# Retuned fp32r block kernel: conditioning-vector broadcast through the PE, wider use of doubled units, reordered norm/FFN start, and a new output stage

A Trainium2 kernel in Tile, reviewed for correctness before it was run.

## The reference

~~~python
import jax
import jax.numpy as jnp
from jax import lax
import numpy as np
D_MODEL = 2048
BATCH = 1
SEQ = 512
DEPTH = 1
HEAD_DIM = 128
SB_HEADS = 8
DSA_HEADS = 8
IDX_HEADS = 16
IDX_DIM = 64
TOPK_MAX = 256
D_FF = 5632
CONV_WIDTH = 3
Q_BLOCK = 128
ROPE_THETA = 10000.0
NORM_EPS = 1e-6
N_MOD = 6
SB_WIDTH = SB_HEADS * HEAD_DIM
DSA_WIDTH = DSA_HEADS * HEAD_DIM
IDX_Q_WIDTH = IDX_HEADS * IDX_DIM
IN_SPLIT_SIZES = (SB_WIDTH, SB_WIDTH, SB_WIDTH, DSA_WIDTH, DSA_WIDTH, DSA_WIDTH,
                  IDX_Q_WIDTH, IDX_DIM, IDX_HEADS, D_MODEL, D_MODEL)
IN_WIDTH = 3 * SB_WIDTH + 3 * DSA_WIDTH + IDX_Q_WIDTH + IDX_DIM + IDX_HEADS + 2 * D_MODEL
kernel_name = "hybrid_stickbreak_dsa_convffn_adaln"
def rmsnorm(x, g):
    xf = x.astype(jnp.float32)
    r = xf * lax.rsqrt(jnp.mean(xf * xf, axis=-1, keepdims=True) + NORM_EPS)
    return (r * g.astype(jnp.float32)).astype(x.dtype)
def rope(t, pos):
    d = t.shape[-1]
    inv_freq = 1.0 / (ROPE_THETA ** (jnp.arange(0, d, 2, dtype=jnp.float32) / d))
    ang = pos.astype(jnp.float32)[..., None] * inv_freq
    cos = jnp.cos(ang)[:, :, None, :]
    sin = jnp.sin(ang)[:, :, None, :]
    tf = t.astype(jnp.float32)
    t1, t2 = tf[..., : d // 2], tf[..., d // 2:]
    return jnp.concatenate([t1 * cos - t2 * sin, t2 * cos + t1 * sin], axis=-1).astype(t.dtype)
def stick_breaking_attention(q, k, v):
    B, S, H, dh = q.shape
    nb = S // Q_BLOCK
    scale = dh ** -0.5
    kpos = jnp.arange(S)
    qb = q.reshape(B, nb, Q_BLOCK, H, dh).transpose(1, 0, 2, 3, 4)
    def block(args):
        q_blk, start = args
        z = jnp.einsum('bqhd,bkhd->bhqk', q_blk, k,
                       preferred_element_type=jnp.float32) * scale
        qpos = start + jnp.arange(Q_BLOCK)
        past = (kpos[None, :] < qpos[:, None])[None, None]
        log1m = jnp.where(past, -jax.nn.softplus(z), 0.0)
        after = lax.cumsum(log1m, axis=3, reverse=True) - log1m
        w = jnp.where(past, jnp.exp(jax.nn.log_sigmoid(z) + after), 0.0)
        return jnp.einsum('bhqk,bkhd->bqhd', w.astype(v.dtype), v)
    starts = jnp.arange(nb, dtype=jnp.int32) * Q_BLOCK
    out = lax.map(block, (qb, starts))
    return out.transpose(1, 0, 2, 3, 4).reshape(B, S, H, dh)
def dsa_attention(q, k, v, qi, ki, wi):
    B, S, H, dh = q.shape
    nb = S // Q_BLOCK
    topk = min(TOPK_MAX, S // 4)
    kpos = jnp.arange(S)
    starts = jnp.arange(nb, dtype=jnp.int32) * Q_BLOCK
    def per_seq(args):
        q_s, k_s, v_s, qi_s, ki_s, wi_s = args
        q_blocks = q_s.reshape(nb, Q_BLOCK, H, dh)
        qi_blocks = qi_s.reshape(nb, Q_BLOCK, IDX_HEADS, IDX_DIM)
        wi_blocks = wi_s.reshape(nb, Q_BLOCK, IDX_HEADS)
        def block(bargs):
            q_b, qi_b, wi_b, start = bargs
            qpos = start + jnp.arange(Q_BLOCK)
            dots = jnp.einsum('qhi,ki->qhk', qi_b, ki_s,
                              preferred_element_type=jnp.float32) * (IDX_DIM ** -0.5)
            score = jnp.einsum('qh,qhk->qk', wi_b.astype(jnp.float32),
                               jax.nn.relu(dots)) * (IDX_HEADS ** -0.5)
            visible = kpos[None, :] <= qpos[:, None]
            score = jnp.where(visible, score, -jnp.inf)
            _, idx = lax.top_k(score, topk)
            k_sel = k_s[idx]
            v_sel = v_s[idx]
            logits = jnp.einsum('qhd,qkhd->qhk', q_b, k_sel,
                                preferred_element_type=jnp.float32) * (dh ** -0.5)
            valid = (idx <= qpos[:, None])[:, None, :]
            p = jax.nn.softmax(jnp.where(valid, logits, -jnp.inf), axis=-1)
            return jnp.einsum('qhk,qkhd->qhd', p.astype(v_s.dtype), v_sel)
        out = lax.map(block, (q_blocks, qi_blocks, wi_blocks, starts))
        return out.reshape(S, H, dh)
    return lax.map(per_seq, (q, k, v, qi, ki, wi))
def mixer(h, pos, w_in, w_a, w_b, w_o):
    B, S, _ = h.shape
    proj = h @ w_in
    offsets = [int(o) for o in np.cumsum(IN_SPLIT_SIZES)[:-1]]
    q_a, k_a, v_a, q_b, k_b, v_b, qi, ki, wi, g_a, g_b = jnp.split(proj, offsets, axis=-1)
    y_a = stick_breaking_attention(q_a.reshape(B, S, SB_HEADS, HEAD_DIM),
                                   k_a.reshape(B, S, SB_HEADS, HEAD_DIM),
                                   v_a.reshape(B, S, SB_HEADS, HEAD_DIM))
    y_a = y_a.reshape(B, S, SB_WIDTH) @ w_a
    y_b = dsa_attention(rope(q_b.reshape(B, S, DSA_HEADS, HEAD_DIM), pos),
                        rope(k_b.reshape(B, S, DSA_HEADS, HEAD_DIM), pos),
                        v_b.reshape(B, S, DSA_HEADS, HEAD_DIM),
                        rope(qi.reshape(B, S, IDX_HEADS, IDX_DIM), pos),
                        rope(ki[:, :, None, :], pos)[:, :, 0, :],
                        wi)
    y_b = y_b.reshape(B, S, DSA_WIDTH) @ w_b
    merged = jax.nn.sigmoid(g_a) * y_a + jax.nn.sigmoid(g_b) * y_b
    return merged @ w_o
def conv_ffn(h, w_up, conv_w, conv_b, w_down):
    u = h @ w_up
    S = u.shape[1]
    up = jnp.pad(u, ((0, 0), (CONV_WIDTH - 1, 0), (0, 0)))
    u = conv_b + sum(conv_w[i] * up[:, i:i + S] for i in range(CONV_WIDTH))
    a, b = jnp.split(u, 2, axis=-1)
    return (jax.nn.silu(a) * b) @ w_down
def setup_inputs(seed: int = 0) -> dict:
    key = jax.random.key(seed)
    ks = jax.random.split(key, 16)
    f32 = jnp.float32
    def nrm(k, shape, scale):
        return jax.random.normal(k, shape, f32) * scale
    x = nrm(ks[0], (BATCH, SEQ, D_MODEL), 1.0)
    c = nrm(ks[1], (BATCH, D_MODEL), 1.0)
    offset = jax.random.randint(ks[2], (BATCH, 1), 0, 4096, dtype=jnp.int32)
    positions = offset + jnp.arange(SEQ, dtype=jnp.int32)[None, :]
    w_in = nrm(ks[3], (DEPTH, D_MODEL, IN_WIDTH), D_MODEL ** -0.5)
    w_a = nrm(ks[4], (DEPTH, SB_WIDTH, D_MODEL), SB_WIDTH ** -0.5)
    w_b = nrm(ks[5], (DEPTH, DSA_WIDTH, D_MODEL), DSA_WIDTH ** -0.5)
    w_o = nrm(ks[6], (DEPTH, D_MODEL, D_MODEL), D_MODEL ** -0.5)
    w_ada = nrm(ks[7], (DEPTH, D_MODEL, N_MOD * D_MODEL), 0.1 * D_MODEL ** -0.5)
    b_ada = nrm(ks[8], (DEPTH, N_MOD * D_MODEL), 0.01)
    g_mix = 1.0 + nrm(ks[9], (DEPTH, D_MODEL), 0.02)
    g_ffn = 1.0 + nrm(ks[10], (DEPTH, D_MODEL), 0.02)
    w_up = nrm(ks[11], (DEPTH, D_MODEL, 2 * D_FF), D_MODEL ** -0.5)
    conv_w = nrm(ks[12], (DEPTH, CONV_WIDTH, 2 * D_FF), CONV_WIDTH ** -0.5)
    conv_b = nrm(ks[13], (DEPTH, 2 * D_FF), 0.01)
    w_down = nrm(ks[14], (DEPTH, D_FF, D_MODEL), D_FF ** -0.5)
    g_final = 1.0 + nrm(ks[15], (D_MODEL,), 0.02)
    return {"x": x, "c": c, "positions": positions, "w_in": w_in, "w_a": w_a, "w_b": w_b,
            "w_o": w_o, "w_ada": w_ada, "b_ada": b_ada, "g_mix": g_mix, "g_ffn": g_ffn,
            "w_up": w_up, "conv_w": conv_w, "conv_b": conv_b, "w_down": w_down,
            "g_final": g_final}
def reference(x, c, positions, w_in, w_a, w_b, w_o, w_ada, b_ada, g_mix, g_ffn,
              w_up, conv_w, conv_b, w_down, g_final):
    c_act = jax.nn.silu(c)
    for layer in range(DEPTH):
        mod = c_act @ w_ada[layer] + b_ada[layer]
        sh1, sc1, gt1, sh2, sc2, gt2 = jnp.split(mod[:, None, :], N_MOD, axis=-1)
        h = rmsnorm(x, g_mix[layer]) * (1 + sc1) + sh1
        x = x + (1 + gt1) * mixer(h, positions, w_in[layer], w_a[layer], w_b[layer], w_o[layer])
        h = rmsnorm(x, g_ffn[layer]) * (1 + sc2) + sh2
        x = x + (1 + gt2) * conv_ffn(h, w_up[layer], conv_w[layer], conv_b[layer], w_down[layer])
    return rmsnorm(x, g_final)
_drawn_inputs = setup_inputs
def setup_inputs(seed=0):
    import zlib
    import numpy as np
    out = dict(_drawn_inputs(seed))
    spreads = {}
    factors = {'b_ada': 3.272, 'g_mix': 3.894, 'g_ffn': 3.973, 'conv_b': 7.941, 'g_final': 2.749}
    for name, (base, spread) in spreads.items():
        noise = np.random.default_rng([zlib.crc32(name.encode()), seed]).standard_normal(out[name].shape)
        drawn = base * np.exp(spread * noise) if base else spread * noise
        out[name] = jnp.asarray(drawn.astype(out[name].dtype))
    for name, factor in factors.items():
        out[name] = (out[name] * factor).astype(out[name].dtype)
    return out
~~~

## The kernel before

This version passed the check below.

Parts that the change does not touch are left out, as marked.

~~~python
from contextlib import ExitStack, contextmanager
from fractions import Fraction
import numpy as np
import concourse.bass as bass
import concourse.tile as tile
from concourse import mybir
from concourse._compat import with_exitstack
F32 = mybir.dt.float32
F32R = mybir.dt.float32r
BF16 = mybir.dt.bfloat16
I32 = mybir.dt.int32
AF = mybir.ActivationFunctionType
ALU = mybir.AluOpType
PSUM = bass.MemoryType.PSUM
P = 128
D = 2048
S = 512
KT = D // P
HD = 128
NH = 8
IDXH = 16
IDXD = 64
TOPK = 128
NQB = S // P
FF = 5632
NJ = FF // P
HALF = S // 2
FIRST = 6
MID = 16
LAST = NJ - FIRST - MID
NQ = 7
NU = 3
LAG = 1
DOUBLE = range(4, 22)
K_ORDER = list(range(1, KT, 2)) + list(range(0, KT, 2))
PAIRS = 31
RAW = 9
URGENT = 150
EPS = 1e-6
NEG = -1.0e30
UNSEEN = -3.0e38
TAKEN = -3.3e38
INV_FREQ = [
# ... lines 44 to 54 left out
FREQ_ORDER = list(range(0, 64, 2)) + list(range(1, 64, 2))
def _turn_parts():
    pi = Fraction(314159265358979323846264338327950288419716939937510, 10**50)
    f = 1 / (2 * pi)
    parts, rest = [], f
    for bits in (14, 26, 38):
        q = Fraction(int(rest * 2**bits), 2**bits)
        parts.append(q)
        rest -= q
    f0, f1, f2 = parts
    return [float(v) for v in (f0, f1, f2, rest, f1 + f2 + rest, f2 + rest, f)]
@with_exitstack
def block_kernel(ctx: ExitStack, tc: tile.TileContext, A: dict, out: bass.AP):
    nc = tc.nc
    sb = ctx.enter_context(tc.tile_pool(name="sb", bufs=1))
    pp = ctx.enter_context(tc.tile_pool(name="pp", bufs=1, space=PSUM))
    dr = ctx.enter_context(tc.tile_pool(name="dr", bufs=1, space=bass.MemoryType.DRAM))
    counter = [0]
    def nm(s):
        counter[0] += 1
        return f"{s}_{counter[0]}"
    def t2k(tag, bufs, dt=F32, w=S):
        return sb.tile([P, w], dt, tag=tag, bufs=bufs, name=nm(tag))
    def wide(dt=F32):
        return t2k("F", PAIRS, dt, 2 * S)
    def narrow():
        return t2k("raw", RAW, w=2 * S)[:, :S]
    spare, homes = {}, {}
    def slot(key):
        if key in spare:
            return spare.pop(key)[:, S:]
        spare[key] = wide()
        homes.setdefault(key, []).append(spare[key])
        return spare[key][:, :S]
    def acc():
        return pp.tile([P, S], F32, tag="acc", bufs=3, name=nm("acc"))
    def att():
        return pp.tile([P, S], F32, tag="att", bufs=4, name=nm("att"))
    def outs():
        return pp.tile([P, S], F32, tag="outs", bufs=1, name=nm("outs"))
    mm = nc.tensor.matmul
    act = nc.scalar.activation
    tt = nc.vector.tensor_tensor
    ts = nc.vector.tensor_scalar
    stt = nc.vector.scalar_tensor_tensor
    const = sb.tile([P, 5, P], F32, tag="const", name="const")
    ident, ones, negones, negtri, causal = (const[:, i, :] for i in range(5))
    vec = sb.tile([P, 96 + 3 * KT], F32, tag="vec", name="vec")
    nc.scalar.dma_start(vec, A["vecs"])
    b_ada = vec[:, :96]
    g_mix, g_ffn, g_fin = (vec[:, 96 + i * KT : 96 + (i + 1) * KT] for i in range(3))
    mask = sb.tile([P, 2, P], BF16, tag="mask", name="mask")
    cw = sb.tile([P, 2 * NJ, 4], F32, tag="cw", name="cw")
    eps = sb.tile([P, 1], F32, tag="eps", name="eps")
    nc.vector.memset(eps, EPS)
    def load(src, w=1024):
        raw = t2k("raw", RAW, w=w)
        nc.sync.dma_start(raw, src)
        return raw
    def parts(raw, w=1024):
        wh = t2k("wh", 3, F32R, w)
        act(wh, raw, AF.Copy)
        wl = t2k("wl", 3, F32R, w)
        tt(wl, raw, wh.bitcast(F32), ALU.subtract)
        return wh, wl
    def prep(src, w=1024):
        return parts(load(src, w), w)
    def mm3(ps, lhs, rhs, first, last, check=True):
        (ah, al), (bh, bl) = lhs[:2], rhs[:2]
        mm(ps, ah, bh, start=first, stop=False, skip_group_check=not check)
        mm(ps, ah, bl, start=False, stop=False, skip_group_check=not check)
        return mm(ps, al, bh, start=False, stop=last, skip_group_check=not check)
    def cols(w, k, n=P):
        return tuple(x[:, k * n : (k + 1) * n] for x in w[:2])
    def proj(ps, chunks, rhs, per=8):
        if not isinstance(chunks, list):
            chunks = [chunks[c] for c in range(chunks.shape[0])]
        n = len(chunks) * per
        for c, src in enumerate(chunks):
            w = prep(src)
            for k in range(per):
                i = c * per + k
                mm3(ps, cols(w, k), rhs[i], i == 0, i == n - 1)
    pins = {}
    def split_room():
        t = wide(F32R)
        return t[:, :S], t[:, S:], t.rearrange("p (s t) -> p s t", s=2)
    def split(src, to=None):
        hi, lo, both = to or split_room()
        pins["hi"] = act(hi, src, AF.Copy)
        tt(lo, src, hi.bitcast(F32), ALU.subtract)
        return hi, lo, both
    def halves(t):
        return [tuple(x[..., i * HALF : (i + 1) * HALF] for x in t) for i in range(2)]
    def blocks(t, n):
        return t.rearrange("p (n t) -> p n t", n=n)
    def two_rooms():
        t = wide(F32R)
        return [(t[:, i * S : i * S + HALF], t[:, i * S + HALF : (i + 1) * S], t[:, i * S : (i + 1) * S]) for i in range(2)], t
    def split_blocks(src):
        rooms, t = two_rooms()
        t = t.rearrange("p (n s t) -> p n s t", n=2, s=2)
        hi, lo = t[:, :, 0], t[:, :, 1]
        src = blocks(src, 2)
        pins["hi"] = act(hi, src, AF.Copy)
        tt(lo, src, hi.bitcast(F32), ALU.subtract)
        return rooms, hi, lo
    def form_1(f, b):
        t = t2k("ta", 2)
        tt(blocks(t, 2), blocks(b, 4)[:, 1::2], blocks(b, 4)[:, :2], ALU.subtract)
        (f["T1"], f["T3"]), *_ = split_blocks(t)
        return t
# ... lines 167 to 182 left out
    def temp(tag):
        return sb.tile([P, 10 * P], F32, tag="soft", name=nm("soft"))[:, : 2 * S] if tag == "soft" else wide()
    def unit(src, f, between=lambda *_: None, late=None, double=True, fresh=False, tag="soft"):
# ... lines 186 to 190 left out
        W = S if double else HALF
        r1, r2, r3 = (bank()[:, :W] for _ in range(3))
        def product(ps, a, name, first, pairs=None):
            pairs = list(pairs or range(n))
            if not double:
# ... lines 196 to 208 left out
        def copied(ps, tag):
            t = t2k(tag, 2) if tag else narrow()
            return t[:, :W], act(t[:, :W], ps, AF.Copy)
        def total(o, parts):
            return tt(o, parts[..., :HALF], parts[..., HALF:], ALU.add)
        def part(o, ps, t):
            if not double:
                return tt(o, ps, t, ALU.add)
# ... lines 217 to 227 left out
        if late:
# ... lines 229 to 233 left out
            p5, last = copied(r3, "ta")
            between(0, last, last_v)
            tt(s, s, a11, ALU.subtract)
            product(r2, parts(s, w), "T2", False)
            u2, last = copied(r2, None)
            c = wide()
            c1, c2 = c[:, :S], c[:, S:]
            steps = late(c1, c2)
            tt(s, a12, s, ALU.subtract)
            tt(a11, a11, a21, ALU.subtract)
            product(r3, parts(s, w), "B22", False)
            b21 = parts(a11, w), parts(a12, w)
            part(c1[:, HALF:], r3, u2)
            next(steps)
            product(r2, b21[0], "T3", False)
            t4 = parts(a22, w)
            next(steps)
            part(c2[:, HALF:], r2, p5)
            next(steps)
            product(r1, b21[1], "B21", True)
            part(c1[:, :HALF], r1, p1)
            next(steps)
            at = n - n // 3 - 1
            with behind(product(r2, t4, "T4", False, range(at))):
                last = next(steps)
            with behind(last):
                product(r2, t4, "T4", False, range(at, n))
            folded(c2[:, :HALF], r2)
            return c1, c2
        def ahead(a):
            with tc.high_priority(URGENT):
                return parts(a, w)
        def summed(o, a, b, op):
            with tc.high_priority(URGENT):
                return tt(o, a, b, op)
        def seed(r):
            with tc.high_priority(URGENT):
                act(r, r2, AF.Copy)
        r4 = (att() if odd_unit else outs())[:, :W]
        if fresh:
            x = f[0]["B11"]
            for r in (r1, r4):
                mm(r[:, :HALF], x[0][:, :P], x[0], start=True, stop=False, skip_group_check=True)
                if double:
                    mm(r[:, HALF:], x[0][:, :P], x[0], start=False, stop=True, skip_group_check=True)
        product(r2, ahead(a11), "B11", True)
        seed(r1)
        s = t2k("raw", RAW, w=w)
        last_v = summed(s, a21, a22, ALU.add)
        product(r3, ahead(s), "T1", True)
        p5, last = copied(r3, "ta")
        between(0, last, last_v)
        summed(s, s, a11, ALU.subtract)
        product(r2, ahead(s), "T2", False)
        seed(r4)
        c = wide()
        c1, c2 = c[:, :S], c[:, S:]
        blocks = c.rearrange("p (b t) -> p b t", b=4)
        product(r1, ahead(a12), "B21", False)
        folded(blocks[:, 0], r1)
        summed(a11, a11, a21, ALU.subtract)
        product(r2, ahead(a11), "T3", False)
        if double:
            g = temp(tag).rearrange("p (b t) -> p b t", b=2)
            o12, o22 = g[:, 0], g[:, 1]
        else:
            o12, o22 = blocks[:, 1], blocks[:, 3]
        last_v = tt(o22, r2, p5, ALU.add)
        between(1, last, last_v)
        summed(a12, a12, s, ALU.subtract)
        product(r4, ahead(a12), "B22", False)
        tt(o12, r4, p5, ALU.add)
        if double:
            total(blocks[:, 1::2], g)
        product(r2, ahead(a22), "T4", False)
        folded(blocks[:, 2], r2)
        return c1, c2
    macc = sb.tile([P, 96, 2], F32, tag="macc", name="macc")
    mod = sb.tile([P, 96], F32, tag="mod", name="mod")
    amp = sb.tile([P, 2, KT], F32, tag="amp", name="amp")
    def c_silu():
        cb = []
        for half in range(2):
            c = t2k("raw", RAW, w=1024)
            nc.sync.dma_start(c, A["c"][:, half * 1024 : (half + 1) * 1024].to_broadcast([P, 1024]))
            act(c, c, AF.Silu)
            cb.append(c)
        return cb
    def ada_half(cb, t, half, tag=("raw", RAW)):
        raw = t2k(*tag, w=1024)
        nc.sync.dma_start(raw, A["w_ada"][t * P : (t + 1) * P, half * 1024 : (half + 1) * 1024])
        stt(raw, raw, 1.0, cb[half], ALU.mult, ALU.mult, accum_out=macc[:, t, half : half + 1])
    @contextmanager
    def behind(*pins):
        with ExitStack() as stack:
            for p in pins:
                stack.enter_context(tc.issue_after(p.ins))
            yield
    def ada_end(a, b):
        o = mod[:, a:b]
        if b - a == 1:
            stt(o, macc[:, a, 0:1], macc[:, a, 1:2], b_ada[:, a:b], ALU.add, ALU.add)
        else:
            tt(o, macc[:, a:b, 0], macc[:, a:b, 1], ALU.add)
            tt(o, o, b_ada[:, a:b], ALU.add)
    cb = c_silu()
    def rms(squares, blocks=range(NQB), bank=outs):
        total = bank()
        at = slice(blocks[0] * P, (blocks[-1] + 1) * P)
        for b in blocks:
            for i, t in enumerate(squares):
                mm(total[:, b : b + 1], t[:, b * P : (b + 1) * P], ones[:, :1], start=b == blocks[0] and i == 0,
                   stop=i == len(squares) - 1, skip_group_check=True)
        r = sb.tile([P, NQB], F32, tag="r", bufs=2, name=nm("r"))
        rb = r[:, blocks[0] : blocks[-1] + 1]
        act(rb, total[:, blocks[0] : blocks[-1] + 1], AF.Sqrt, scale=1.0 / D, bias=eps)
        nc.vector.reciprocal(rb, rb)
        wide = t2k("T", 2)
        for b in blocks:
            ts(wide[:, b * P : (b + 1) * P], ident, r[:, b : b + 1], None, ALU.mult)
        yield
        out = bank()
        mm(out[:, at], ones, wide[:, at], start=True, stop=True)
        yield out
    xt, pairs_x = [], []
    qi_ps = [acc() for _ in range(3)] + [att() for _ in range(4)]
    norm = None
    def load_x(i):
        t = wide()
        pairs_x.append(t)
        xt.extend((t[:, :S], t[:, S:]))
        if i:
            nc.sync.dma_start(t.rearrange("p (n t) -> p n t", n=2), A["x"][2 * i : 2 * i + 2].rearrange("n p t -> p n t"))
        else:
            nc.sync.dma_start(xt[0], A["x"][0])
    def add_squares(i):
        if i:
            sq = sb.tile([P, 10 * P], F32, tag="soft", name=nm("soft"))[:, : 2 * S]
            act(sq, pairs_x[i], AF.Square)
            tt(total, total, sq, ALU.add)
        else:
            act(total, pairs_x[0], AF.Square)
    load_x(0)
    total = wide()
    for k in range(KT):
        x = xt[k]
        if k == 6:
            nc.sync.dma_start(const, A["consts"][:, :5])
            past = t2k("w", 2)[:, :P]
            nc.sync.dma_start(past, A["consts"][:, 5])
            nc.gpsimd.tensor_copy(mask[:, 0, :], ident)
            nc.gpsimd.tensor_copy(mask[:, 1, :], past)
        t = KT + k
        for half in range(2):
            ada_half(cb, t, half)
        if k == KT - 1:
            norm = rms([total[:, :S], total[:, S:]])
            next(norm)
        ada_end(t, t + 1)
        stt(amp[:, 0, k : k + 1], mod[:, t : t + 1], 1.0, g_mix[:, k : k + 1], ALU.add, ALU.mult)
        h0 = t2k("ta", 2)
        act(h0, x, AF.Copy, scale=amp[:, 0, k : k + 1])
        h0 = split(h0)
        w = prep(A["w_qi"][k], NQ * P)
        for j in range(NQ):
            mm3(qi_ps[j], cols(w, j), h0, k == 0, k == KT - 1)
            if k == KT - 1 and j == 0:
                rstd = t2k("T", 2)
                act(rstd, next(norm), AF.Copy)
        if k == 0:
            nc.sync.dma_start(xt[1], A["x"][1])
        if k % 2 == 0:
            add_squares(k // 2)
        elif k + 1 < KT:
            load_x((k + 1) // 2)
    dram = lambda name, n, w=S: [dr.tile([P, w], F32, tag=f"{name}{i}", name=f"{name}{i}") for i in range(n)]
    save = nc.gpsimd.dma_start
    qid, hd_, vd, rd = dram("qid", 8), dram("hd", KT // 2), dram("vd", 8), dram("rd", 1)[0]
    save(rd, rstd)
    def modulate(x, k, which, h, at=slice(0, S)):
        xn = t2k("w", 2)
        tt(xn[:, at], x[:, at], rstd[:, at], ALU.mult)
        act(h[:, at], xn[:, at], AF.Identity, scale=amp[:, which, k : k + 1],
            bias=mod[:, 48 * which + k : 48 * which + k + 1])
        return h
    def evac(ps, key, vector=False):
        o = slot(key)
        if vector:
            nc.vector.tensor_copy(o, ps)
        else:
            act(o, ps, AF.Copy)
        return o
    EARLY = (3, 7, 11)
    h = []
    f = [{} for _ in range(KT // 2)]
    def forms_late(p):
        form_2(f[p], pairs_x[p], form_1(f[p], pairs_x[p]))
    pv = None
    for k in range(KT):
        for half in range(2):
            ada_half(cb, k, half)
        ada_end(k, k + 1)
        modulate(xt[k], k, 0, xt[k])
        h.append(split(xt[k]))
        w = prep(A["w_va"][k])
        if k == 0:
            for j in range(NQ):
                save(qid[j], evac(qi_ps[j], "qi"))
            pv = [outs()] + [acc() for _ in range(3)] + [att() for _ in range(4)]
        if k % 2 == 0:
            save(hd_[k // 2], xt[k])
# ... lines 445 to 450 left out
    TN = IDXD + IDXH
# ... lines 452 to 478 left out
    def rope_tables():
        f0, f1, f2, f3, f123, f23, fr = _turn_parts()
        inv = sb.tile([64, 1], F32, tag="inv", name="inv")
# ... lines 482 to 488 left out
        for half in range(2):
            at = slice(half * HALF, (half + 1) * HALF)
            q1, q2 = (t[:, at] for t in turn)
            tmp = sb.tile([P, 5 * HALF], F32, tag="soft", name=nm("soft"))[:64]
# ... lines 493 to 530 left out
        TWO_PI = float(np.nextafter(np.float32(2 * np.pi), np.float32(0)))
# ... lines 532 to 543 left out
    def shift_queries():
# ... lines 545 to 558 left out
        for j in range(NQ):
            for half in range(2):
                w = sb.tile([P, 1024], F32, tag="soft", name=nm("soft"))
# ... lines 562 to 568 left out
        tt(corr[:, :, 0], corr[:, :, 0], corr[:, :, 1], ALU.add)
    def swapped(o, src, half, n=P):
        for i in range(0, n, 2 * half):
            lo, hi = slice(i, i + half), slice(i + half, i + 2 * half)
# ... lines 573 to 575 left out
    def index_ropes():
# ... lines 577 to 581 left out
        for j in range(9):
            r = t2k("w", 2)
            soft = sb.tile([P, 10 * P], F32, tag="soft", name=nm("soft"))
# ... lines 585 to 607 left out
    ada_left = [(t, half) for t in range(32, 80) for half in range(2)]
    def some_ada(n=1, tag=("raw", RAW)):
        for _ in range(n):
            if ada_left:
# ... lines 612 to 620 left out
    for u in range(32):
        def between(i, *pins):
            with behind(*pins):
                next(work)
# ... lines 625 to 627 left out
        for i, o in enumerate(pair):
            if u >= 16:
                sig = act(o, o, AF.Sigmoid)
            save(xd[2 * u + i], o)
    def fetch(src, key, rows=slice(0, P)):
        t = slot(key)
        save(t[rows], src[rows])
# ... lines 635 to 656 left out
    def strips(a, b, c):
        return [b[:, 3 * P : 4 * P], c[:, : 2 * P], b[:, : 3 * P], a[:, : 4 * P]]
    def of_soft(soft):
        return soft[:, 6 * P :], soft[:, : 4 * P], soft[:, 4 * P : 6 * P]
    bias = [causal]
    def indexer():
# ... lines 663 to 670 left out
        wi = sb.tile([P, NQB, IDXH], F32, tag="wi", name="wi")
# ... lines 672 to 707 left out
        for b in range(1, NQB):
            sc = bias[b]
            for i in range(TOPK // 8):
                m8 = sb.tile([P, 8], F32, tag="m8", bufs=2, name=nm("m8"))
# ... lines 712 to 731 left out
    def stick_1(hd):
# ... lines 733 to 736 left out
        soft = sb.tile([P, 10 * P], F32, tag="soft", name=nm("soft"))
# ... lines 738 to 748 left out
        return zs, soft
    def stick_2(zs, soft):
        for n in (1, 2, 0):
            sp = of_soft(soft)[n]
# ... lines 753 to 760 left out
    def stick_3(zs, soft, later):
# ... lines 762 to 771 left out
        for n in (1, 2, 0):
            W = (S, S, 2 * P)[n]
# ... lines 774 to 828 left out
    def sparse_1(q, k):
        m = sb.tile([P, NQB], F32, tag="m", bufs=2, name=nm("m"))
        s = sb.tile([P, NQB], F32, tag="s", bufs=2, name=nm("s"))
        soft = sb.tile([P, 10 * P], F32, tag="soft", name=nm("soft"))
        lg = strips(*(acc() for _ in range(3)))
        p = strips(*of_soft(soft))
        for b in (2, 0, 1, 3):
            W = (b + 1) * P
# ... lines 837 to 850 left out
    def sparse_3(p, scaled):
# ... lines 852 to 858 left out
        for n in (1, 2, 0):
            W = (S, S, 2 * P)[n]
# ... lines 861 to 918 left out
    x1d = [dr.tile([P, S], F32, tag=f"x1d{j}", name=f"x1d{j}") for j in range(KT)]
    x1 = []
    def squares(x, j, done, add=nc.gpsimd.tensor_tensor, tag="w"):
        sq = t2k("T", 2) if j == 0 else t2k(tag, 2)
        act(sq, x, AF.Square)
# ... lines 924 to 927 left out
    todo = []
    def between(i, *pins):
        if todo:
            completed(*todo.pop(0))
# ... lines 932 to 934 left out
    def completed(j, c):
# ... lines 936 to 939 left out
        squares(c, j, sums, tt, "T")
    def residual(c, j, x, at=slice(0, S)):
        stt(c[:, at], c[:, at], mod[:, 32 + j : 33 + j], x[:, at], ALU.mult, ALU.add)
    sums = []
    L, R = slice(0, HALF), slice(HALF, S)
    def norm_late(c1, c2):
# ... lines 946 to 949 left out
        r = sb.tile([P, NQB], F32, tag="r", bufs=2, name=nm("r"))
        def add_up(t, blocks, first=False):
            for b in blocks:
                mm(total[:, b : b + 1], t[:, b * P : (b + 1) * P], ones[:, :1], start=first and b == blocks[0],
# ... lines 954 to 975 left out
        def finish_left():
            tile_of(1, L)
            for i in range(2):
                nc.gpsimd.dma_start(x1d[KT - 2 + i], c[i])
        norm2.extend([rstd, finish_left, lambda: [add_up(t, range(2)) for t in sq] + [invert(0)], lambda: spread(L)])
        yield spread(R)
    norm2 = []
    for u in range(KT // 2):
        late = norm_late if u == KT // 2 - 1 else None
        if late:
            xr = []
            for j in (2 * u, 2 * u + 1):
                xr.append(t2k("w", 2))
                nc.gpsimd.dma_start(xr[-1], A["x"][j])
        c = unit(A["w_o"][u], f, between, late, fresh=u < 2)
        if not late:
            todo.extend((2 * u + i, c[i]) for i in range(2))
        if u == KT // 2 - 2:
            while todo:
                between(0)
            some_ada(len(ada_left))
            ada_end(48, 80)
            stt(amp[:, 1, :], mod[:, 64:80], 1.0, g_ffn, ALU.add, ALU.mult)
    rstd, finish_left, *left_norm = norm2
    with behind(sig):
        nc.scalar.dma_start(cw, A["conv"])
    yd = [dr.tile([P, 2 * S], F32, tag=f"yd{j}", name=f"yd{j}") for j in range(NJ // 2)]
    def conv(u, j):
        t = t2k("w", 2)
        act(t, u, AF.Identity, scale=cw[:, j, 2:3], bias=cw[:, j, 3:4])
        stt(t[:, 1:], u[:, : S - 1], cw[:, j, 1:2], t[:, 1:], ALU.mult, ALU.add)
        stt(t[:, 2:], u[:, : S - 2], cw[:, j, 0:1], t[:, 2:], ALU.mult, ALU.add)
        return t
    def finish(j, ua, ub):
        a = conv(ua, 2 * j)
        act(a, a, AF.Silu)
        yield
        b = conv(ub, 2 * j + 1)
        tt(a, a, b, ALU.mult)
        nc.gpsimd.dma_start(yd[j // 2][:, j % 2 * S : (j % 2 + 1) * S], a)
    ups = [bank() for bank in (acc, att) for _ in range(NU)]
    f = [{} for _ in range(KT // 2)]
    def plain(k, operands, w=None):
        w = w or prep(A["w_up0"][k], 2 * NU * P)
        for i, ps in enumerate(ups):
            for at, b in operands:
                (wh, wl), (bh, bl) = cols(w, i), b[:2]
                o = ps[:, at] if at else blocks(ps, 2)
                mm(o, wh, bh, start=k == 0 and at == R, stop=False, skip_group_check=True)
                mm(o, wh, bl, start=False, stop=False, skip_group_check=True)
                last = mm(o, wl, bh, start=False, stop=k == KT - 1, skip_group_check=True)
        return last
    def modulated(k, at):
        x = modulate(x1[k], k, 1, x1[k], at)[:, at]
        q = f[k // 2]
        if k % 2:
            if at == R:
                q["B21"], q["B22"] = two_rooms()[0]
            return split(x, q["B22" if at == R else "B21"])
        if at == R:
            right = slot("right").bitcast(F32R)
            return split(x, (right[:, :HALF], right[:, HALF:], None))
        q["B11"] = split(x, room(k // 2))
        return q["B11"]
    AHEAD = 3
    first_w = []
    for j in range(KT):
        if j == KT - 2:
            first = modulated(0, R)
            hi = pins["hi"]
            with behind(hi):
                finish_left()
        x = slot("x")
        nc.gpsimd.dma_start(x, x1d[j])
        x1.append(x)
    for k in range(AHEAD):
        with behind(*([hi] if k == 2 else [])):
            first_w.append(prep(A["w_up0"][k], 2 * NU * P))
        if k:
            with behind(hi):
                first = modulated(k, R)
        last = plain(k, [(R, first)], first_w[k])
        if k < len(left_norm):
            with behind(last):
                left_norm[k]()
    for p in range(KT // 2):
        for k in (2 * p, 2 * p + 1):
            if k < AHEAD:
                plain(k, [(L, modulated(k, L))], first_w[k])
            elif k % 2:
                (f[p]["B21"], f[p]["B22"]), *x = split_blocks(modulate(x1[k], k, 1, x1[k]))
                plain(k, [(None, x)])
            else:
                plain(k, [(L, modulated(k, L)), (R, modulated(k, R))])
        if p >= LAG:
            b = homes["x"][p - LAG]
            form_2(f[p - LAG], b, form_1(f[p - LAG], b))
    for p in range(KT // 2 - LAG, KT // 2):
        form_2(f[p], homes["x"][p], form_1(f[p], homes["x"][p]))
    ups = [evac(ps, "ups") for ps in ups]
    todo = [finish(j, *ups[2 * j : 2 * j + 2]) for j in range(NU)]
    chain = None
    def later(i, *pins):
        if todo and next(todo[0], todo) is todo:
            todo.pop(0)
    for j in range(NU, NJ):
        todo.append(finish(j, *unit(A["w_up"][j - NU], f, later, fresh=j < NU + 2)))
    while todo:
        later(0)
    def group(src, first, n, stop, done):
        chunks = [(c, min(8, n - c)) for c in range(0, n, 8)]
        def weights(j):
            return [prep(src[j, :, c * P : (c + m) * P], m * P) for c, m in chunks]
        y = []
        ps = acc(), att()
        for c, m in chunks:
            w = [prep(src[j, :, c * P : (c + m) * P], m * P) for j in range(2)]
            for k in range(c, c + m, 2):
                r = load(yd[(first + k) // 2])
                for i in range(2):
                    y.append(split(r[:, i * S : (i + 1) * S]))
                    for j in range(2):
                        mm3(ps[j], cols(w[j], k + i - c), y[-1], k + i == 0, k + i == n - 1)
# ... lines 1099 to 1101 left out
        for j in range(2, stop):
            ps = (acc, att)[j % 2]()
            ws = ahead
            ahead = weights(j + 1) if j + 1 < KT else None
            for (c, m), w in zip(chunks, ws):
                for k in range(c, c + m):
# ... lines 1108 to 1112 left out
    def pair_forms():
        for p in range(MID // 2):
            r = load(yd[FIRST // 2 + p])
            f[p]["B11"] = split(r[:, :HALF], room(p))
            (f[p]["B21"], f[p]["B22"]), *_ = split_blocks(r[:, S:])
            yield
            form_2(f[p], r, form_1(f[p], r))
            yield
    work = pair_forms()
    def keep(j, ps):
        save(sumd[j], evac(ps, "sum"))
        if j > 1:
            run(work)
    group(A["w_down0"], 0, FIRST, KT, keep)
    run(work, MID)
    sumd2 = dram("sume", KT)
    for u in range(KT // 2):
        for i, o in enumerate(unit(A["w_down1"][u], f)):
            j = 2 * u + i
            t = t2k("w", 2)
            save(t, sumd[j])
            tt(o, o, t, ALU.add)
            save(sumd2[j], o)
    x1, sums = [], []
    cb = []
    def add_to(j, ps, at=slice(0, S)):
        t = t2k("ta", 2)
        save(t[:, at], sumd2[j][:, at])
        tt(t[:, at], ps[:, at], t[:, at], ALU.add)
        stt(x1[j][:, at], t[:, at], mod[:, 80 + j : 81 + j], x1[j][:, at], ALU.mult, ALU.add)
    def prepare(j):
        if not cb:
            cb.extend(c_silu())
        x1.append(slot("x"))
        nc.sync.dma_start(x1[j], x1d[j])
        t = 80 + j
        for half in range(2):
            ada_half(cb, t, half)
        ada_end(t, t + 1)
        ts(mod[:, t : t + 1], mod[:, t : t + 1], 1.0, None, ALU.add)
    def done(j, ps):
        prepare(j)
        add_to(j, ps)
        squares(x1[j], j, sums)
        if j % 3 == 1:
            act(x1[j], x1[j], AF.Copy, scale=g_fin[:, j : j + 1])
    y, chunks, ahead = group(A["w_down"], FIRST + MID, LAST, KT - 1, done)
    j = KT - 1
    ps = acc(), acc()
    prepare(j)
    last = t2k("w", 2)
    for half in range(2):
        at = slice(half * HALF, (half + 1) * HALF)
        for (c, m), w in zip(chunks, ahead):
            for k in range(c, c + m):
                mm3(ps[half][:, at], cols(w, k - c), tuple(t[:, at] for t in y[k][:2]), k == 0, k == LAST - 1)
        add_to(j, ps[half], at)
        act(last[:, at], x1[j][:, at], AF.Square)
        *_, rstd = rms(sums + [last], range(2 * half, 2 * half + 2), att)
        copy = t2k("ta", 2)
        act(copy[:, at], rstd[:, at], AF.Copy)
        for i in range(KT):
            if i % 4 == 0:
                o = t2k("raw", RAW, w=1024).rearrange("p (n t) -> p n t", n=4)
            if i % 3 == 1:
                nc.gpsimd.tensor_tensor(o[:, i % 4], x1[i][:, at], copy[:, at], ALU.mult)
            else:
                stt(o[:, i % 4], x1[i][:, at], g_fin[:, i : i + 1], rstd[:, at], ALU.mult, ALU.mult)
            if i % 4 == 3:
                nc.sync.dma_start(out[i - 3 : i + 1, :, at].rearrange("n p t -> p n t"), o)
def _layout(i):
    asc = np.ascontiguousarray
    a = {}
    a["x"] = asc(i["x"][0].T).reshape(KT, P, S)
    a["c"] = asc(i["c"])
    a["positions"] = asc(i["positions"])
    a["inv_freq"] = np.array(INV_FREQ, np.float32)[FREQ_ORDER].reshape(64, 1)
    r, c = np.arange(P)[:, None], np.arange(P)[None, :]
    a["consts"] = asc(np.stack([
        (r == c).astype(np.float32),
        np.ones((P, P), np.float32),
        -np.ones((P, P), np.float32),
        -(r >= c).astype(np.float32),
        np.where(c <= r, 0.0, NEG).astype(np.float32),
        np.where(r < c, 0.0, NEG).astype(np.float32),
    ], axis=1))
    col = lambda v: v.reshape(-1, P).T
    a["vecs"] = asc(np.concatenate([col(i["b_ada"][0]), col(i["g_mix"][0]), col(i["g_ffn"][0]), col(i["g_final"])], axis=1))
    a["w_ada"] = asc(i["w_ada"][0].T)
    w = i["w_in"][0]
    rot = np.array(FREQ_ORDER)
    head = np.concatenate([rot, 64 + rot])
    heads = (np.arange(NH)[:, None] * HD + head[None, :]).ravel()
    def tiles(m):
        k, n = m.shape
        return asc(m.reshape(k // 1024, 8, P, n // P, P).transpose(3, 0, 2, 1, 4)).reshape(n // P, k // 1024, P, 1024)
    sec = lambda n: w[:, n * 1024 : (n + 1) * 1024]
    qi = sec(6)
    a["w_qi"] = asc(qi[:, : NQ * P]).reshape(KT, P, NQ * P)
    a["w_qiT"] = asc(qi[:, : NQ * P].T).reshape(NQ, P, D)
    a["w_qi7"] = tiles(qi[:, NQ * P :])[0]
    tn = IDXD + IDXH
    a["w_tail"] = asc(w[:, 7168:7248].reshape(2, 8, P, tn).transpose(0, 2, 1, 3)).reshape(2, P, 8 * tn)
    a["w_va"] = asc(sec(2)).reshape(KT, P, 1024)
    a["w_vb"] = asc(sec(5).reshape(KT, P, 2, S)[K_ORDER].reshape(8, 2, P, 2, S).transpose(3, 0, 2, 1, 4)).reshape(
        2, 8, P, 2 * S)
    a["w_a"] = tiles(i["w_a"][0])[:, 0]
    a["w_b"] = tiles(i["w_b"][0])[:, 0]
    def quarters(m1, m2):
        k, n = m1.shape
        m = np.stack([m1, m2]).reshape(2, k // 256, 2, P, n // P, P)
        return asc(m.transpose(4, 0, 2, 3, 1, 5)).reshape(n // P, 4, P, k // 2)
    a["w_x"] = np.concatenate([
        quarters(sec(0), sec(1)), quarters(sec(3)[:, heads], sec(4)[:, heads]),
        quarters(w[:, 7248 : 7248 + D], w[:, 7248 + D :]),
    ])
    wo = i["w_o"][0].reshape(D, KT // 2, 2, P)
    a["w_o"] = quarters(wo[:, :, 0].reshape(D, -1), wo[:, :, 1].reshape(D, -1))
    up = i["w_up"][0]
    first = up.reshape(D, 2, NJ, P)[:, :, :NU].transpose(0, 2, 1, 3)
    a["w_up0"] = asc(first).reshape(KT, P, 2 * NU * P)
    a["w_up"] = quarters(up[:, NU * P : FF], up[:, FF + NU * P :])
    cv = np.concatenate([i["conv_w"][0], i["conv_b"]], axis=0)
    a["conv"] = asc(cv.reshape(4, 2, NJ, P).transpose(3, 2, 1, 0)).reshape(P, 2 * NJ, 4)
    wd = i["w_down"][0]
    def rows(first, n):
        return asc(wd[first * P : (first + n) * P].reshape(n, P, KT, P).transpose(2, 1, 0, 3)).reshape(KT, P, n * P)
    a["w_down0"] = rows(0, FIRST)
    mid = wd[FIRST * P : (FIRST + MID) * P].reshape(MID * P, KT // 2, 2, P)
    a["w_down1"] = quarters(mid[:, :, 0].reshape(MID * P, -1), mid[:, :, 1].reshape(MID * P, -1))
    a["w_down"] = rows(FIRST + MID, LAST)
    return a
def kernel(**inputs):
    import concourse.bacc as _bacc
    from concourse.bass_utils import run_bass_kernel_spmd as _run
    arrays = _layout({k: np.asarray(v) for k, v in inputs.items()})
    nc = _bacc.Bacc("TRN2", target_bir_lowering=False, num_devices=1)
    aps, maps = {}, {}
    for name, a in arrays.items():
        maps[f"in_{name}"] = a
        aps[name] = nc.dram_tensor(f"in_{name}", a.shape, mybir.dt.from_np(a.dtype), kind="ExternalInput").ap()
    out = nc.dram_tensor("out_x", (KT, P, S), F32, kind="ExternalOutput").ap()
    with tile.TileContext(nc) as tc:
        block_kernel(tc, aps, out)
    r = _run(nc, [maps], core_ids=[0])
    return np.ascontiguousarray(r.results[0]["out_x"].reshape(D, S).T)[None]
~~~

## The change

The change shortens the start, the middle and the tail of the block kernel. At the start, `c` is loaded as eight rows and broadcast to all partitions by selector matmuls, and spare matmuls keep the PE busy while the first loads arrive. In the middle, more `w_x` units use the doubled form, one weight addition moves to GpSimd, and the left-half norm is interleaved with the first `w_up` products. At the end, the stored partial sum is added early, `g_final` is folded into `x1`, and the output is written as paired half-sequence tiles that the host puts back in order.

~~~diff
--- before.py
+++ after.py
@@ -30,9 +30,9 @@
 LAST = NJ - FIRST - MID
 NQ = 7
 NU = 3
 LAG = 1
-DOUBLE = range(4, 22)
+DOUBLE = range(4, 30)
 K_ORDER = list(range(1, KT, 2)) + list(range(0, KT, 2))
 PAIRS = 31
 RAW = 9
 URGENT = 150
@@ -99,24 +99,23 @@
     stt = nc.vector.scalar_tensor_tensor
     const = sb.tile([P, 5, P], F32, tag="const", name="const")
     ident, ones, negones, negtri, causal = (const[:, i, :] for i in range(5))
     vec = sb.tile([P, 96 + 3 * KT], F32, tag="vec", name="vec")
-    nc.scalar.dma_start(vec, A["vecs"])
     b_ada = vec[:, :96]
     g_mix, g_ffn, g_fin = (vec[:, 96 + i * KT : 96 + (i + 1) * KT] for i in range(3))
     mask = sb.tile([P, 2, P], BF16, tag="mask", name="mask")
     cw = sb.tile([P, 2 * NJ, 4], F32, tag="cw", name="cw")
     eps = sb.tile([P, 1], F32, tag="eps", name="eps")
     nc.vector.memset(eps, EPS)
     def load(src, w=1024):
         raw = t2k("raw", RAW, w=w)
-        nc.sync.dma_start(raw, src)
+        pins["load"] = nc.sync.dma_start(raw, src)
         return raw
     def parts(raw, w=1024):
         wh = t2k("wh", 3, F32R, w)
         act(wh, raw, AF.Copy)
         wl = t2k("wl", 3, F32R, w)
-        tt(wl, raw, wh.bitcast(F32), ALU.subtract)
+        pins["lo"] = tt(wl, raw, wh.bitcast(F32), ALU.subtract)
         return wh, wl
     def prep(src, w=1024):
         return parts(load(src, w), w)
     def mm3(ps, lhs, rhs, first, last, check=True):
@@ -278,10 +277,14 @@
                     mm(r[:, HALF:], x[0][:, :P], x[0], start=False, stop=True, skip_group_check=True)
         product(r2, ahead(a11), "B11", True)
         seed(r1)
         s = t2k("raw", RAW, w=w)
-        last_v = summed(s, a21, a22, ALU.add)
+        if tag == "F":
+            nc.gpsimd.tensor_tensor(s, a21, a22, ALU.add)
+        else:
+            summed(s, a21, a22, ALU.add)
         product(r3, ahead(s), "T1", True)
+        last_v = pins["lo"]
         p5, last = copied(r3, "ta")
         between(0, last, last_v)
         summed(s, s, a11, ALU.subtract)
         product(r2, ahead(s), "T2", False)
@@ -318,84 +321,136 @@
             nc.sync.dma_start(c, A["c"][:, half * 1024 : (half + 1) * 1024].to_broadcast([P, 1024]))
             act(c, c, AF.Silu)
             cb.append(c)
         return cb
-    def ada_half(cb, t, half, tag=("raw", RAW)):
+    def ada_load(t, half, tag=("raw", RAW)):
         raw = t2k(*tag, w=1024)
         nc.sync.dma_start(raw, A["w_ada"][t * P : (t + 1) * P, half * 1024 : (half + 1) * 1024])
+        return raw
+    def ada_half(cb, t, half, tag=("raw", RAW), raw=None):
+        if raw is None:
+            raw = ada_load(t, half, tag)
         stt(raw, raw, 1.0, cb[half], ALU.mult, ALU.mult, accum_out=macc[:, t, half : half + 1])
-    @contextmanager
-    def behind(*pins):
-        with ExitStack() as stack:
-            for p in pins:
-                stack.enter_context(tc.issue_after(p.ins))
-            yield
     def ada_end(a, b):
         o = mod[:, a:b]
         if b - a == 1:
             stt(o, macc[:, a, 0:1], macc[:, a, 1:2], b_ada[:, a:b], ALU.add, ALU.add)
         else:
             tt(o, macc[:, a:b, 0], macc[:, a:b, 1], ALU.add)
             tt(o, o, b_ada[:, a:b], ALU.add)
-    cb = c_silu()
-    def rms(squares, blocks=range(NQB), bank=outs):
-        total = bank()
-        at = slice(blocks[0] * P, (blocks[-1] + 1) * P)
-        for b in blocks:
-            for i, t in enumerate(squares):
-                mm(total[:, b : b + 1], t[:, b * P : (b + 1) * P], ones[:, :1], start=b == blocks[0] and i == 0,
-                   stop=i == len(squares) - 1, skip_group_check=True)
-        r = sb.tile([P, NQB], F32, tag="r", bufs=2, name=nm("r"))
-        rb = r[:, blocks[0] : blocks[-1] + 1]
-        act(rb, total[:, blocks[0] : blocks[-1] + 1], AF.Sqrt, scale=1.0 / D, bias=eps)
-        nc.vector.reciprocal(rb, rb)
-        wide = t2k("T", 2)
-        for b in blocks:
-            ts(wide[:, b * P : (b + 1) * P], ident, r[:, b : b + 1], None, ALU.mult)
-        yield
-        out = bank()
-        mm(out[:, at], ones, wide[:, at], start=True, stop=True)
-        yield out
-    xt, pairs_x = [], []
-    qi_ps = [acc() for _ in range(3)] + [att() for _ in range(4)]
-    norm = None
+    @contextmanager
+    def behind(*pins):
+        with ExitStack() as stack:
+            for p in pins:
+                stack.enter_context(tc.issue_after(p.ins))
+            yield
     def load_x(i):
         t = wide()
         pairs_x.append(t)
         xt.extend((t[:, :S], t[:, S:]))
         if i:
             nc.sync.dma_start(t.rearrange("p (n t) -> p n t", n=2), A["x"][2 * i : 2 * i + 2].rearrange("n p t -> p n t"))
         else:
             nc.sync.dma_start(xt[0], A["x"][0])
+    def busy(t, ps, n):
+        for _ in range(n):
+            mm(ps[:, :P], t, t, start=True, stop=True, skip_group_check=True)
+    def c_rows():
+        some = t2k("ta", 2)[:, :P]
+        nc.vector.memset(some, 1.0)
+        busy(some, outs(), 4)
+        silu = t2k("w", 2)[:, :1]
+        act(silu, eps, AF.Silu)
+        hi, lo = (t2k("wh", 3, F32R, 1024)[:8, i * HALF : (i + 1) * HALF] for i in range(2))
+        act(hi, rows, AF.Copy)
+        which = t2k("wl", 3, F32R, 1024)[:8]
+        nc.vector.tensor_copy(which[:, :S], pick[:, :S])
+        tt(lo, rows, hi.bitcast(F32), ALU.subtract)
+        act(which[:, S:], pick[:, S:], AF.Copy)
+        cb = []
+        for half in range(2):
+            c = t2k("raw", RAW, w=1024)
+            for n in range(2):
+                ps = att()
+                for part in (hi, lo):
+                    for i in range(2):
+                        r = 4 * half + 2 * n + i
+                        last = mm(ps[:, i * HALF : (i + 1) * HALF], which[:, r * P : (r + 1) * P], part,
+                           start=i == 0 and part is hi, stop=part is lo, skip_group_check=True)
+                act(c[:, n * S : (n + 1) * S], ps, AF.Silu)
+            cb.append(c)
+        with behind(last):
+            busy(some, outs(), 8)
+        return cb
+    rows = t2k("T", 2)[:8, :HALF]
+    pick = sb.tile([P, 10 * P], F32, tag="soft", name=nm("soft"))[:8, : 8 * P]
+    nc.sync.dma_start(rows, A["c"].rearrange("o (r t) -> (o r) t", r=8))
+    nc.scalar.dma_start(pick, A["pick"])
+    nc.scalar.dma_start(vec, A["vecs"])
+    first_ada = [ada_load(KT, half) for half in range(2)]
+    xt, pairs_x = [], []
+    load_x(0)
+    first_qi = load(A["w_qi"][0], NQ * P)
+    cb = c_rows()
+    def rms(squares, blocks=range(NQB), bank=outs, keep=0):
+        total = bank()
+        at = slice(blocks[0] * P, (blocks[-1] + 1) * P)
+        if keep:
+            warm = bank()
+            busy(ones, warm, 2 * keep)
+        for i, t in enumerate(squares):
+            for b in blocks:
+                last = mm(total[:, b : b + 1], t[:, b * P : (b + 1) * P], ones[:, :1], start=b == blocks[0] and i == 0,
+                          stop=i == len(squares) - 1, skip_group_check=True)
+        if keep:
+            with behind(last):
+                busy(ones, warm, keep)
+        r = sb.tile([P, NQB], F32, tag="r", bufs=2, name=nm("r"))
+        rb = r[:, blocks[0] : blocks[-1] + 1]
+        pins["root"] = act(rb, total[:, blocks[0] : blocks[-1] + 1], AF.Sqrt, scale=1.0 / D, bias=eps)
+        nc.vector.reciprocal(rb, rb)
+        wide = t2k("T", 2)
+        for b in blocks:
+            ts(wide[:, b * P : (b + 1) * P], ident, r[:, b : b + 1], None, ALU.mult)
+        yield
+        while True:
+            out = bank()
+            mm(out[:, at], ones, wide[:, at], start=True, stop=True)
+            yield out
+    qi_ps = [acc() for _ in range(3)] + [att() for _ in range(4)]
+    norm = None
     def add_squares(i):
         if i:
             sq = sb.tile([P, 10 * P], F32, tag="soft", name=nm("soft"))[:, : 2 * S]
             act(sq, pairs_x[i], AF.Square)
             tt(total, total, sq, ALU.add)
         else:
             act(total, pairs_x[0], AF.Square)
-    load_x(0)
     total = wide()
+    scale = []
     for k in range(KT):
-        x = xt[k]
         if k == 6:
-            nc.sync.dma_start(const, A["consts"][:, :5])
             past = t2k("w", 2)[:, :P]
-            nc.sync.dma_start(past, A["consts"][:, 5])
+            with behind(pins["load"]):
+                nc.sync.dma_start(const, A["consts"][:, :5])
+                nc.sync.dma_start(past, A["consts"][:, 5])
             nc.gpsimd.tensor_copy(mask[:, 0, :], ident)
             nc.gpsimd.tensor_copy(mask[:, 1, :], past)
         t = KT + k
         for half in range(2):
-            ada_half(cb, t, half)
+            with behind(*scale[:1] if k == 1 else []):
+                ada_half(cb, t, half, raw=first_ada[half] if k == 0 else None)
+        x = xt[k]
         if k == KT - 1:
             norm = rms([total[:, :S], total[:, S:]])
             next(norm)
         ada_end(t, t + 1)
-        stt(amp[:, 0, k : k + 1], mod[:, t : t + 1], 1.0, g_mix[:, k : k + 1], ALU.add, ALU.mult)
+        scale.append(stt(amp[:, 0, k : k + 1], mod[:, t : t + 1], 1.0, g_mix[:, k : k + 1], ALU.add, ALU.mult))
         h0 = t2k("ta", 2)
         act(h0, x, AF.Copy, scale=amp[:, 0, k : k + 1])
         h0 = split(h0)
-        w = prep(A["w_qi"][k], NQ * P)
+        with behind(*scale[-1:] if k == 0 else []):
+            w = parts(load(A["w_qi"][k], NQ * P) if k else first_qi, NQ * P)
         for j in range(NQ):
             mm3(qi_ps[j], cols(w, j), h0, k == 0, k == KT - 1)
             if k == KT - 1 and j == 0:
                 rstd = t2k("T", 2)
@@ -1014,11 +1069,14 @@
         tt(a, a, b, ALU.mult)
         nc.gpsimd.dma_start(yd[j // 2][:, j % 2 * S : (j % 2 + 1) * S], a)
     ups = [bank() for bank in (acc, att) for _ in range(NU)]
     f = [{} for _ in range(KT // 2)]
-    def plain(k, operands, w=None):
+    def plain(k, operands, w=None, amid=None):
         w = w or prep(A["w_up0"][k], 2 * NU * P)
         for i, ps in enumerate(ups):
+            if amid and i == NU:
+                with behind(last):
+                    amid()
             for at, b in operands:
                 (wh, wl), (bh, bl) = cols(w, i), b[:2]
                 o = ps[:, at] if at else blocks(ps, 2)
                 mm(o, wh, bh, start=k == 0 and at == R, stop=False, skip_group_check=True)
@@ -1047,18 +1105,21 @@
                 finish_left()
         x = slot("x")
         nc.gpsimd.dma_start(x, x1d[j])
         x1.append(x)
+    sums_left, spread_left = left_norm
+    right = [first]
     for k in range(AHEAD):
         with behind(*([hi] if k == 2 else [])):
             first_w.append(prep(A["w_up0"][k], 2 * NU * P))
-        if k:
-            with behind(hi):
-                first = modulated(k, R)
-        last = plain(k, [(R, first)], first_w[k])
-        if k < len(left_norm):
-            with behind(last):
-                left_norm[k]()
+        last = plain(k, [(R, right[k])], first_w[k], spread_left if k == 1 else None)
+        if k == 0:
+            for i in range(1, AHEAD):
+                with behind(pins["hi"]):
+                    right.append(modulated(i, R))
+                if i == 1:
+                    with behind(last, pins["hi"]):
+                        sums_left()
     for p in range(KT // 2):
         for k in (2 * p, 2 * p + 1):
             if k < AHEAD:
                 plain(k, [(L, modulated(k, L))], first_w[k])
@@ -1082,8 +1143,12 @@
         todo.append(finish(j, *unit(A["w_up"][j - NU], f, later, fresh=j < NU + 2)))
     while todo:
         later(0)
     def group(src, first, n, stop, done):
+        def prep(src, w):
+            raw = load(src, w)
+            with tc.high_priority(URGENT):
+                return parts(raw, w)
         chunks = [(c, min(8, n - c)) for c in range(0, n, 8)]
         def weights(j):
             return [prep(src[j, :, c * P : (c + m) * P], m * P) for c, m in chunks]
         y = []
@@ -1134,12 +1199,9 @@
             tt(o, o, t, ALU.add)
             save(sumd2[j], o)
     x1, sums = [], []
     cb = []
-    def add_to(j, ps, at=slice(0, S)):
-        t = t2k("ta", 2)
-        save(t[:, at], sumd2[j][:, at])
-        tt(t[:, at], ps[:, at], t[:, at], ALU.add)
+    def add_to(j, t, at=slice(0, S)):
         stt(x1[j][:, at], t[:, at], mod[:, 80 + j : 81 + j], x1[j][:, at], ALU.mult, ALU.add)
     def prepare(j):
         if not cb:
             cb.extend(c_silu())
@@ -1149,14 +1211,18 @@
         for half in range(2):
             ada_half(cb, t, half)
         ada_end(t, t + 1)
         ts(mod[:, t : t + 1], mod[:, t : t + 1], 1.0, None, ALU.add)
+        t = t2k("ta", 2)
+        save(t, sumd2[j])
+        add_to(j, t)
+    def scaled(j, at=slice(0, S)):
+        act(x1[j][:, at], x1[j][:, at], AF.Copy, scale=g_fin[:, j : j + 1])
     def done(j, ps):
         prepare(j)
         add_to(j, ps)
         squares(x1[j], j, sums)
-        if j % 3 == 1:
-            act(x1[j], x1[j], AF.Copy, scale=g_fin[:, j : j + 1])
+        scaled(j)
     y, chunks, ahead = group(A["w_down"], FIRST + MID, LAST, KT - 1, done)
     j = KT - 1
     ps = acc(), acc()
     prepare(j)
@@ -1167,25 +1233,31 @@
             for k in range(c, c + m):
                 mm3(ps[half][:, at], cols(w, k - c), tuple(t[:, at] for t in y[k][:2]), k == 0, k == LAST - 1)
         add_to(j, ps[half], at)
         act(last[:, at], x1[j][:, at], AF.Square)
-        *_, rstd = rms(sums + [last], range(2 * half, 2 * half + 2), att)
-        copy = t2k("ta", 2)
-        act(copy[:, at], rstd[:, at], AF.Copy)
-        for i in range(KT):
-            if i % 4 == 0:
-                o = t2k("raw", RAW, w=1024).rearrange("p (n t) -> p n t", n=4)
-            if i % 3 == 1:
-                nc.gpsimd.tensor_tensor(o[:, i % 4], x1[i][:, at], copy[:, at], ALU.mult)
+        norm = rms(sums + [last], range(2 * half, 2 * half + 2), att, 2 * half)
+        next(norm)
+        rstd = next(norm)
+        with behind(pins["root"]):
+            scaled(j, at)
+        if half == 0:
+            copy = t2k("ta", 2)
+            act(copy[:, at], next(norm)[:, at], AF.Copy)
+        for p in range(KT // 2):
+            o = t2k("raw", RAW, w=S).rearrange("p (n t) -> p n t", n=2)
+            x = blocks(homes["x"][-KT // 2 + p], 2)[:, :, at]
+            r = lambda t: t[:, None, at].to_broadcast([P, 2, HALF])
+            if half == 0 and p in (2, 4, 6):
+                nc.gpsimd.tensor_tensor(o, x, r(copy), ALU.mult)
             else:
-                stt(o[:, i % 4], x1[i][:, at], g_fin[:, i : i + 1], rstd[:, at], ALU.mult, ALU.mult)
-            if i % 4 == 3:
-                nc.sync.dma_start(out[i - 3 : i + 1, :, at].rearrange("n p t -> p n t"), o)
+                stt(o, x, 1.0, r(rstd), ALU.mult, ALU.mult)
+            nc.sync.dma_start(out[half, p], o.rearrange("p n t -> p (n t)"))
 def _layout(i):
     asc = np.ascontiguousarray
     a = {}
     a["x"] = asc(i["x"][0].T).reshape(KT, P, S)
     a["c"] = asc(i["c"])
+    a["pick"] = asc(np.repeat(np.eye(8, dtype=np.float32), P, axis=1))
     a["positions"] = asc(i["positions"])
     a["inv_freq"] = np.array(INV_FREQ, np.float32)[FREQ_ORDER].reshape(64, 1)
     r, c = np.arange(P)[:, None], np.arange(P)[None, :]
     a["consts"] = asc(np.stack([
@@ -1250,9 +1322,10 @@
     aps, maps = {}, {}
     for name, a in arrays.items():
         maps[f"in_{name}"] = a
         aps[name] = nc.dram_tensor(f"in_{name}", a.shape, mybir.dt.from_np(a.dtype), kind="ExternalInput").ap()
-    out = nc.dram_tensor("out_x", (KT, P, S), F32, kind="ExternalOutput").ap()
+    out = nc.dram_tensor("out_x", (2, KT // 2, P, S), F32, kind="ExternalOutput").ap()
     with tile.TileContext(nc) as tc:
         block_kernel(tc, aps, out)
     r = _run(nc, [maps], core_ids=[0])
-    return np.ascontiguousarray(r.results[0]["out_x"].reshape(D, S).T)[None]
+    o = r.results[0]["out_x"].reshape(2, KT // 2, P, 2, HALF).transpose(0, 4, 1, 3, 2)
+    return np.ascontiguousarray(o.reshape(S, D))[None]
~~~

## The check

The check is the build for the chip, then a run in the instruction-level simulator with its race detector on. The run must end, and the outputs must be finite and agree with the reference within bounds. The ways it can end:

A. it passes
B. a data race: two accesses to the same memory (SBUF, PSUM or DRAM) that nothing orders, a PSUM bank conflict among them
C. a semaphore race: a wait that different increments can meet, or an increment or clear that is not ordered with a wait and can change what the wait sees
D. deadlock or hang: instructions wait on each other for ever, whether the build finds the cycle, the simulator stops, or the run times out
E. NaN or inf turns up in an output or on the way
F. wrong values: finite, but they differ from the reference by more than the check allows
G. a read of memory that was never written or still holds another tile's data, or an access out of bounds
H. the build refuses the kernel: no space, an operand or instruction that the hardware rules do not allow, or a check of the builder such as low-precision accumulation
I. the chip stops the program with an error

## The review, before the run

**Broadcast of `c`.** `pick` is `np.repeat(np.eye(8), P, axis=1)`, so the stationary slice `which[:, r*P:(r+1)*P]` has ones only in row r. The product is row r of `rows` on all 128 partitions. With `r = 4*half + 2*n + i`, column `half*1024 + n*512 + i*256 + t` receives c[256r+t], which is correct.

Only the first matmul in each bank has `start`. Columns 256:512 then find clear bits and overwrite, and both `lo` passes accumulate. This matches the zero-region rule in the Trainium skill's PSUM page. `hi` and `lo` are separate `wh` tiles, so two of three slots are used. Only rows 0..7 are read, and all were written.

**Start-up slots.** The `raw` tag holds two `first_ada`, one `first_qi` and two `cb`: 5 of 9. The four `att` tiles are released by the Silu reads before `qi_ps` writes them. The `outs` tiles from `busy` are never read. `vec` is loaded before `ada_end`, and `const` before its first use.

**Ordering edges.** Each `behind` in the change names an earlier instruction: `scale[0]`, `pins["load"]`, `pins["lo"]`, `pins["hi"]`, `pins["root"]` or `last`. None closes a cycle. `pins` exists before the first `load`. `pins["lo"]` is the subtraction inside `ahead(s)`, traced before `between(0, ...)`.

**`rms`.** With the loops swapped, the single `start` still comes first, and the other columns begin on clear bits. The generator is now endless, but both visible users call `next`. The unpacking `*_, rstd` is gone. `warm` is a separate bank.

**`DOUBLE` to 30.** This place deserves the least trust, because the `w_x` call and its `work` steps are not shown.
- The operand forms fill about 4 + 8 + 8 + 8 = 28 of 31 `F` tiles. A unit needs `c` and, with tag "F", one temporary; these two fit in what remains. Units 4 to 21 already ran this way. It could deadlock if `work` held an `F` tile in units 22 to 29, or one `soft` tile across a yield if that tag is used.
- `seed` relies on written bits being set over all 512 columns. Units 4 to 21 leave full-width bits, and units 22 to 29 follow them. The return to half width at unit 30 needs only the left half. `w_o` starts with `fresh`.

**GpSimd add.** `s`, `a21` and `a22` are used as SBUF weight tiles, so no PSUM operand reaches that engine.

**FFN start.** `right` holds three operands in the same `F` allocation order as before: "right", then the k=1 rooms, then the other half of "right". The three `first_w` fill the `wh`/`wl` slots as before. `sums_left` is still traced before `spread_left`, and both before any L modulation. In `plain`, `last` is set before `i == NU`.

**`group`.** The local `prep` only raises priority. First-write order within a tag is kept, so `wh` slots are granted in code order.

**Tail arithmetic.** `prepare` adds sumd2·(1+gt2), then `add_to(j, ps)` adds ps·(1+gt2): the same sum as before. Squares are taken before `scaled`. For j=15, each half is squared and then scaled separately. `scaled` covers every j, so dropping `g_fin` from the last product is right.

**Tail layout.** `-KT // 2 + p` runs -8..-1. There are 16 `slot("x")` calls in each of the two phases, so `homes["x"]` pairs x1[2p] with x1[2p+1]. The broadcast [P,1,256] to [P,2,256] is a zero step. `stt` has one PSUM input; GpSimd reads the SBUF `copy`. The host transpose (0,4,1,3,2) gives token half·256+t and feature p·256+n·128+partition, which is correct.

**Tail slots.** `att`: total, two outs, then total, warm and out, with releases in between. `T`: `sums` plus one `wide` at a time. `y` 22 + x1 8 = 30 of 31 `F`.

**Numerics.** The `hi`+`lo` split keeps nearly fp32 precision for `c`. The other changes only reorder roundings.

Chances: A 77, B 2, C 1, D 8, E 1, F 5, G 2, H 3, I 1.

Forecast: A.

## The result

The version passed the check. It also gave the right result on a Trainium2 chip.

## Why

The version passes. It also gave the right result on a Trainium2 chip. No earlier try and no run with a part left out is shown. The slips below come from reading the code and were not run.

**Broadcast of `c`.** Each bank gets four matmuls per `n`: `hi` for two column halves, then `lo` for the same two.
- `start=i == 0 and part is hi` is true for the first of the four alone. On trn2 a start clears the written-bits of the whole bank in the quadrants it writes, as the Trainium skill's "PSUM — Partial Sum Buffer" states. Columns 256:512 are therefore overwritten by their first matmul, and both `lo` products add.
- With `start=part is hi` the sum would still work if the first half's `lo` came before the second half's `hi`. In the printed order, the second start would clear the first half's bits. Its `lo` product would then replace `hi`, giving finite wrong values.

**Swapped loops in `rms`.** The start condition `b == blocks[0] and i == 0` still holds for exactly one matmul, and it is still the first. With `start=i == 0` on every column, the new order would give wrong sums: each later column's start would clear the bits of the columns before it, and their second product would overwrite the first instead of adding. In the old order, a later column's clear would do no harm, since each column was finished first. The swap keeps the sums right because the single start precedes every other matmul into `total`, and the other columns are disjoint and begin on clear bits.

**The early partial sum.** `prepare` runs `ts(mod[:, t : t + 1], mod[:, t : t + 1], 1.0, None, ALU.add)` before `add_to(j, t)`. Both additions therefore use 1+gt2. With the two swapped, `sumd2` would be weighted by gt2 alone.

**Folding in `g_final`.** `squares(x1[j], j, sums)` is traced before `scaled(j)`. For j = 15, `act(last[:, at], x1[j][:, at], AF.Square)` comes before `scaled(j, at)`. The accesses share `x1[j]`, so Tile keeps that order. Scaling first would put g_final into the mean square. `scaled` covers every j, which is what allows the final `stt` to multiply by 1.0.

**Output stage.** `homes["x"][-KT // 2 + p]` runs from -8 to -1 and gives the last eight pair tiles. Each holds x1[2p] and x1[2p+1] side by side. The device writes axes (half, p, partition, n, t). The host's `transpose(0, 4, 1, 3, 2)` gives token half·256+t and feature p·256+n·128+partition. Exchanging the last two axes would scramble features without any tool message.

**Two readers of the last norm.** In the first half, `rstd` and the source of `copy` come from separate `next(norm)` calls, so they are separate banks. GpSimd reads `copy` in SBUF, as it must, since it has no path to PSUM.

**Left norm.** `sums_left()` is traced after `plain(0, ...)`. `spread_left` is traced inside `plain(1, ...)`. Both come before the first `modulated(k, L)`. Moving either behind the loop that makes those calls would have left the left columns of `rstd` unwritten, or made from sums not yet taken, when read.

**The GpSimd addition.** When `tag == "F"` the sum leaves VectorE, so it can no longer serve as a VectorE pin. `last_v = pins["lo"]` takes the subtraction made by `parts` for that same operand, which is on VectorE.

**`DOUBLE` to 30.** The units run in the changed range finished and were numerically right. The printed lines do not contain the `w_x` call, its tag or the `work` steps. That the `F` and `soft` slots suffice, and that the written-bits `seed` relies on are set, is therefore shown by the outcome only.

## On a chip

The Trainium skill's PSUM page says written-bits persist from the previous kernel in a process and that wrong accumulation raises no error. The chip run gave the right result, but nothing shown says what state it started from or how often it was run.

## The review in hindsight

The forecast was right. The deciding steps were those that closed the tail by arithmetic: "the same sum as before" for the early `sumd2`, "Squares are taken before `scaled`", and the transpose worked out to "feature p·256+n·128+partition". The single `start` per bank was also checked in both new places, the broadcast and `rms`.

The step named as least trusted, the wider `DOUBLE`, rested on "about 4 + 8 + 8 + 8 = 28 of 31 `F` tiles". That count leans on lines left out above. It was marked as approximate and given 8 points for a deadlock, which fits the evidence.

One point was passed over quickly: the review found the `pins["lo"]` edge free of a cycle but did not say why the pin had to change. The sum had moved to GpSimd, and `issue_after` orders only instructions on the pin's own engine. This does not affect the forecast.

## What to carry to other kernels

When matmul loops that share a PSUM bank are reordered, recheck that no start comes after another column's partial sum has begun and before it is finished, since on trn2 a start clears the bits of the whole bank in the quadrants written. When a scale or a partial addition is moved earlier, list every reader of that buffer and check which side of the move each falls on. When the output layout changes, write out the device axes and the host transpose index by index.
